# A change to a kernel

A Trainium2 kernel in raw Bass. Each change is traced through the code before it is run; then its result is given, and at the end why.

## The inputs

From the reference program:

~~~python
D_MODEL = 1024
BATCH = 1
SEQ = 512
DEPTH = 2
EPS = 1e-6
D_FF = 4 * D_MODEL
N_EVEN = (DEPTH + 1) // 2
N_ODD = DEPTH // 2
CHUNK = 128
BLOCK_Q = 128
REL_BUCKETS = 32
REL_MAX_DIST = 128
N_BIAS_HEADS = 8
SSD_D_INNER = D_MODEL
SSD_HEAD_DIM = 64
SSD_HEADS = SSD_D_INNER // SSD_HEAD_DIM
SSD_GROUPS = 4
SSD_STATE = 128
SSD_CONV = 4
SSD_CONV_CH = SSD_D_INNER + 2 * SSD_GROUPS * SSD_STATE
DIFF_HEADS = N_BIAS_HEADS
DIFF_HEAD_DIM = D_MODEL // (2 * DIFF_HEADS)
DIFF_QK = DIFF_HEADS * 2 * DIFF_HEAD_DIM
DIFF_V = DIFF_HEADS * 2 * DIFF_HEAD_DIM
EVEN_SPLITS = (SSD_D_INNER, SSD_CONV_CH, SSD_HEADS, DIFF_QK, DIFF_QK, DIFF_V)
EVEN_IN = sum(EVEN_SPLITS)
EVEN_MIX = SSD_D_INNER + DIFF_V
RET_HEADS = 4
RET_QK_DIM = 128
RET_V_DIM = 256
ROPE_BASE = 10000.0
SWA_HEADS = N_BIAS_HEADS
SWA_KV_HEADS = 2
SWA_HEAD_DIM = 64
WINDOW = 128
ODD_IN = sum(ODD_SPLITS)
ODD_MIX = RET_HEADS * RET_V_DIM + SWA_HEADS * SWA_HEAD_DIM
HEAD_DIM = 64
N_GDN = 6
N_NSA = 6
N_NSA_KV = 2
def setup_inputs(seed=0):
    out = dict(first_inputs(seed))
    for name, value in second_inputs(seed + 1).items():
        if name != "x":
            out[name + "_2"] = value
    return out
def setup_inputs(seed=0):
    import zlib
    import numpy as np
    out = dict(_drawn_inputs(seed))
    spreads = {}
    factors = {'e_conv_b': 5.192,
     'e_D': 8.0,
     'o_sinks': 8.0,
     'ln_mix_2': 6.505,
     'gdn_norm_2': 23.199,
     'nsa_pe_k_2': 8.0,
     'nsa_norm_2': 64.0,
     'sb_norm_2': 64.0,
     'ln_ffn_2': 8.0,
     'ln_ple_2': 64.0,
     'ple_norm_2': 184.601,
     'ln_final_2': 170.0,
     'nsa_pe_v_2': 8.0}
    for name, (base, spread) in spreads.items():
        noise = np.random.default_rng([zlib.crc32(name.encode()), seed]).standard_normal(out[name].shape)
        drawn = base * np.exp(spread * noise) if base else spread * noise
        out[name] = jnp.asarray(drawn.astype(out[name].dtype))
    for name, factor in factors.items():
        out[name] = (out[name] * factor).astype(out[name].dtype)
    return out
~~~

## The kernel

This version passes the check below. Parts that the changes do not touch are left out, as marked.

~~~python
from contextlib import ExitStack, contextmanager
import numpy as np
import concourse.bass as bass
from concourse import mybir
P = 128
F32 = mybir.dt.float32
F32R = mybir.dt.float32r
I32 = mybir.dt.int32
ACT = mybir.ActivationFunctionType
ALU = mybir.AluOpType
AX = mybir.AxisListType.X
D = 1024
DT = D // P
S = 512
TC = S // P
EPS = 1e-6
NEG = -1e30
COLS = 512
SLOTS = 2
DEEP = 4
# ... lines 21 to 37 left out
    for order, (program, begin, length) in enumerate(threads):
# ... lines 39 to 41 left out
        share = next(first[4], None)
# ... lines 43 to 68 left out
    def sbuf(self, name, shape):
        return self.stack.enter_context(self.k.sbuf(name, shape))
    def psum(self, name, shape):
        return self.stack.enter_context(self.k.psum(name, shape))
    def semaphores(self, lane, names):
        made = [self.stack.enter_context(self.nc.semaphore(f"{lane}_{name}")) for name in names.split()]
        self.held += made
        return made
# ... lines 77 to 144 left out
        self.at = {}
# ... lines 146 to 148 left out
    def sbuf(self, name, shape, dtype=F32):
        return self.nc.sbuf_tensor(self.unique(name), shape, dtype)
# ... lines 151 to 156 left out
def bias_window(rows, head, heads, at, width, n=S + P):
# ... lines 158 to 169 left out
    at = 2 * D
    vec_rows = scratch[:, at:at + 3 * P].rearrange("p (g n) -> p g n", g=3)
    at = 3 * D + S
    tab = scratch[0:REL_BUCKETS, at:at + HEADS + S]
    values, near = scratch[0:HEADS, at + 2 * S:at + 3 * S + P], scratch[0:HEADS, 6 * D:6 * D + BAND + P]
    at = 5 * D + S
# ... lines 176 to 180 left out
    rows = [
        (0, 0, 64, a["norm_gains"].rearrange("l n (f p) -> (l n f) p", p=P)),
        (0, 64, 64, a["e_conv_w"].rearrange("a t (f p) -> (a t f) p", p=P)),
        (1, 0, 96, a["mod_b"].rearrange("l s (f p) -> (l s f) p", p=P)),
        (1, 96, 16, a["e_conv_b"].rearrange("a (f p) -> (a f) p", p=P)),
        (1, 112, 8, a["e_ssd_norm"].rearrange("a (f p) -> (a f) p", p=P)),
# ... lines 187 to 229 left out
                nc.tensor.transpose(banks[:, 7, g * P:g * P + n], vec_rows[0:n, g, :], k.at["ident"][0:n, 0:n]).then_inc(vec_turned, 1)
# ... lines 231 to 235 left out
                    last = nc.tensor.transpose(banks[:, f % 6, c * P:(c + 1) * P], x_rows[:, c, f * P:(f + 1) * P], k.at["ident"])
# ... lines 237 to 305 left out
def modulation_lane(k, r, lane, name, a, blocks, ring, acc, time_of, taken):
    nc = k.nc
    w = modulation_rows(a)
    U, B, CHUNKS = ring.shape[1], acc.shape[1], len(blocks) * DT
# ... lines 310 to 344 left out
        for (s, part), wait in zip(blocks, done):
# ... lines 346 to 354 left out
    (scaled, hi_done, h_ready) = r.semaphores(name, "scaled hi_done h_ready")
# ... lines 356 to 423 left out
def inverse_root(k, act, out, log, total, scale, log_done, nth=1):
    nc = k.nc
    nc.scalar.activation(log, total, ACT.Ln, bias=k.at["eps"][0:log.shape[0], :], scale=scale).then_inc(log_done, 1)
    act.wait_ge(log_done, nth)
    return nc.scalar.activation(out, log, ACT.Exp, scale=-0.5)
def copy_out(nc, engine, dst, src, scale=None):
    if engine == "act":
        return nc.scalar.activation(dst, src, ACT.Copy, scale=1.0 if scale is None else scale)
# ... lines 432 to 440 left out
    (squared, stat_done, log_done, rstd_done, scaled, hi_done, h_ready) = r.semaphores(
        "input", "squared stat_done log_done rstd_done scaled hi_done h_ready")
# ... lines 443 to 482 left out
    def __init__(self, kind, load, at, width, out, chunks=(), scale=None, tile=0, func=None, moving=None, ready=(), each=()):
        self.kind, self.load, self.at, self.width, self.out = kind, load, at, width, out
        self.chunks, self.scale, self.tile, self.func, self.moving, self.ready, self.each = chunks, scale, tile, func, moving, ready, each
# ... lines 486 to 500 left out
     rows_out, feat_out) = r.semaphores(
# ... lines 502 to 508 left out
        at = part % HELD * P
# ... lines 510 to 516 left out
        before = items[users[part - HELD][-1]]
# ... lines 518 to 529 left out
    def leave(engine, m):
        item = items[m]
        if item.kind == "sums":
            step = nc.vector.tensor_tensor(item.out, view(m), item.scale, ALU.add)
        elif item.func is not None:
            step = nc.scalar.activation(item.out, view(m), item.func)
        else:
            step = copy_out(nc, engine, item.out, view(m), item.scale)
        return step.then_inc(freed[m % 2], 1)
# ... lines 539 to 647 left out
    dt, dt_a, eacs, to_end, total = (decays[:, i, :] for i in range(5))
    v, mag, u, w1, corr, neg = (tmp[:, i, :] for i in range(6))
    (rows_in, turn_done, step, neg_a, d_copied, exp_done, log_done, exact_done, dt_done, sum_done, steps_ready) = r.semaphores(
        "steps", "rows_in turn_done step neg_a d_copied exp_done log_done exact_done dt_done sum_done steps_ready")
# ... lines 652 to 664 left out
            last = nc.tensor.transpose(stat[:, c * H:(c + 1) * H], dt_t[0:H, c * P:(c + 1) * P], k.at["ident"][0:H, 0:H])
# ... lines 666 to 678 left out
        nc.scalar.activation(u, mag, ACT.Exp, scale=-1.0).then_inc(exp_done, 1)
# ... lines 680 to 720 left out
    dt, dt_a, eacs, to_end, total = (decays[:, i, :] for i in range(5))
    x_rows, x_dt, x_end, y, state = (scratch[:, i * N:(i + 1) * N].rearrange("p (h d) -> p h d", h=H) for i in range(5))
    at = 5 * N
# ... lines 724 to 768 left out
                last = nc.tensor.transpose(two(0)[:, f * P:(f + 1) * P], xbc[:, f, here(c)], k.at["ident"])
            last.then_inc(x_turned, 1)
            for g in range(G):
                last = nc.tensor.transpose(banks[:, 2, g * P:(g + 1) * P], xbc[:, DT + g, here(c)], k.at["ident"])
# ... lines 773 to 782 left out
                nc.tensor.matmul(banks[:, 4 + g % 2, :], k.at["after"], steps[:, g % 2, :, :], start=True, stop=True).then_inc(seg_done, 1)
# ... lines 784 to 812 left out
                last = nc.tensor.transpose(two(0)[:, f * P:(f + 1) * P], y[:, 2 * f:2 * f + 2, :].rearrange("p h d -> p (h d)"), k.at["ident"])
# ... lines 814 to 898 left out
BAND = 2 * P
# ... lines 900 to 906 left out
def diff_lane(k, r, lane, qT, kT, v_rows, v_ready, neg_lam, out_gain, mixT, banks, bias_kept, BEGIN, UNIT):
    nc = k.nc
    UNITS, DEEP_D = HEADS * TC, 3
    probs, attn_t = r.sbuf("diff_probs", [P, DEEP_D, 2, S]), r.sbuf("attn_t", [P, 2, S])
    bias = r.sbuf("diff_bias", [P, 2, S])
    neg_max, sums, weight = (r.sbuf(name, [P, DEEP_D, 2]) for name in ("diff_max", "diff_sums", "diff_weight"))
    sq, rstd = r.sbuf("diff_sq", [P, S]), r.sbuf("diff_rstd", [P, S])
    logits, turned, out_ps, stat = banks[:, 0:2, :], banks[:, 2, :], banks[:, 3:5, :], banks[:, 5, :]
# ... lines 915 to 920 left out
        h, qb = divmod(n, TC)
# ... lines 922 to 962 left out
                    last = nc.tensor.transpose(turned[:, b * P:(b + 1) * P], probs[:, n % DEEP_D, 0, b * P:(b + 1) * P], k.at["ident"])
# ... lines 964 to 1011 left out
    def _(act):
        steps = []
        for n in range(UNITS):
            h, qb, _, at = unit(n)
# ... lines 1016 to 1018 left out
        for time, what, n in in_time(steps):
# ... lines 1020 to 1030 left out
            elif what == "exp":
                _, _, keys, _ = unit(n)
                p = n % DEEP_D
                for m in range(2):
                    act.wait_ge(shifted, 2 * n + m + 1)
                    nc.scalar.activation(probs[:, p, m, 0:keys], probs[:, p, m, 0:keys], ACT.Exp, scale=-1.0, bias=neg_max[:, p, m:m + 1],
                                         accum_out=sums[:, p, m:m + 1]).then_inc(exp_done, 1)
# ... lines 1038 to 1047 left out
    def __init__(self, kind, source, tiles, width=COLS, rows=False, evac=None, moving=None, ready=None, pieces=1, gap=0.0, after=None, conv=None, owner=None):
        self.kind, self.source, self.tiles, self.width, self.rows = kind, source, tiles, width, rows
        self.evac, self.moving, self.ready, self.pieces, self.gap, self.after, self.conv = evac, moving, ready, pieces, gap, after, conv
# ... lines 1051 to 1076 left out
        at = begin
        before = 0
# ... lines 1079 to 1094 left out
        before = self.holder(n, q)
# ... lines 1096 to 1098 left out
def weights_lane(ch, lane):
# ... lines 1100 to 1102 left out
    def _(sp):
        for n, b in enumerate(blocks):
# ... lines 1105 to 1113 left out
            width = whole.shape[2] // b.pieces
# ... lines 1115 to 1137 left out
def up_lane(ch, lane, name, numbers, first_set, finish_dst=None, owner=None, hooks={}):
# ... lines 1139 to 1168 left out
    def _(pe):
        for i, b in enumerate(blocks):
            for q in range(b.quarters):
                hi, lo = b.held(ch.w_hi, q), b.held(ch.w_lo, q)
                for j in range(b.js):
# ... lines 1174 to 1181 left out
                    if j == 0 and q == b.quarters - 1 and i in hooks:
                        for wait in blocks[i - 1].leaves:
                            pe.wait_ge(*wait)
                        for n, item in enumerate(hooks[i]):
                            for wait in item.ready:
                                pe.wait_ge(*wait)
                            for c in range(DT):
                                total = nc.tensor.matmul(out[:, 4 - 4 * b.set, n * DT + c:n * DT + c + 1], item.moving[:, c * P:(c + 1) * P],
# ... lines 1190 to 1234 left out
    def _(dve):
        for i, b in enumerate(blocks):
            for j in range(b.js):
# ... lines 1238 to 1249 left out
                mine, ps = acc[:, b.nth % 2, j, :], bank(b, j)
# ... lines 1251 to 1317 left out
def residual_lane(ch, lane, name, last, y_done, temp, post=None, partial=None):
# ... lines 1319 to 1382 left out
    def _(pe):
        for f in range(DT):
            yield y_end(f) + 2.0
            pe.wait_ge(squared, f + 1)
            total = nc.tensor.matmul(out[:, 0, :], k.at["ones"], temp[:, f, :], start=(f == 0), stop=(f == DT - 1))
        total.then_inc(stat_done, 1)
    return ready, [built_time(f) + (2.2 if f in on_pool else 1.9) for f in range(DT)]
def chain_norm_lane(ch, lane, name, added, times, temp, stat, gain, shift=None):
    k, nc = ch.k, ch.k.nc
    T1 = times[-1] + 2.4
    (squared, stat_done, log_done, rstd_done, scaled, hi_done, h_ready) = ch.r.semaphores(
        name, "squared stat_done log_done rstd_done scaled hi_done h_ready")
# ... lines 1395 to 1412 left out
    def _(pe):
        for f in range(DT):
            yield times[f] + 1.1
            pe.wait_ge(squared, f + 1)
            total = nc.tensor.matmul(stat, k.at["ones"], temp[:, f, :], start=(f == 0), stop=(f == DT - 1))
# ... lines 1418 to 1438 left out
def even_mixer(k, a, tiles):
# ... lines 1440 to 1442 left out
    with k.sbuf("lam_cols", [P, 2]) as lam_cols, nc.semaphore("bias_kept") as bias_kept:
# ... lines 1444 to 1450 left out
def even_scan(k, a, xbc, qT, kT, scratch):
    nc = k.nc
    w = a["e_w_in"][0]
    with Region(k) as r:
# ... lines 1455 to 1463 left out
        BEGIN, PACE = 7.5, 4.1
        blocks = [(0, 2), (1, 0), (1, 1), (1, 2), (2, 0), (2, 1)]
        taken = []
        sums = modulation_lane(k, r, r.lane(0.0, 1.0), "mod", a, blocks, mod_ring, mod_acc, lambda n: 14.0 + PACE * n, taken)
# ... lines 1468 to 1477 left out
        at, placed = BEGIN, []
# ... lines 1479 to 1519 left out
        items, at = values + outs, 6.0
# ... lines 1521 to 1592 left out
def retention_lane(k, r, lane, qkT, v_rows, gT, table, table_in, gammas, rotated, banks, BEGIN, ROUND):
# ... lines 1594 to 1601 left out
    score_ps, turned, out_ps, new_ps = (banks[:, b, :] for b in range(4))
    (score_done, scored, xi_done, turn_done, kz_done, out_done, out_left, new_done, state_done, squared, stat_done, log_done, rstd_done,
     normed, gated) = r.semaphores(
# ... lines 1605 to 1629 left out
                    last = nc.tensor.transpose(turned[:, h * P:(h + 1) * P], qkT[:, H + h, here(c)], k.at["ident"])
# ... lines 1631 to 1736 left out
def window_lane(k, r, lane, a, sqT, k_dup, v_rows, mix, cos_done, banks, BEGIN, ROUND):
# ... lines 1738 to 1741 left out
    probs, probs_t = r.sbuf("probs", [P, 2, 2, TC, BAND]), r.sbuf("probs_t", [P, 2, 2, BAND])
    neg_max, gap, sums = (r.sbuf(name, [P, 2, 2, TC]) for name in ("neg_max", "sink_gap", "sums"))
    logits, turned, out_ps = banks[:, 0:2, 0:BAND], banks[:, 2, :].rearrange("p (u n) -> p u n", u=2), banks[:, 3, :]
    (first_in, band_in, sinks_in, sinks_turned, logit_done, shifted, max_done, gap_done, sink_done, exp_done, sum_done, recip_done, scaled, turn_done,
     turn_out, pv_done, left_done) = r.semaphores(
# ... lines 1747 to 1780 left out
                        last = nc.tensor.transpose(turned[:, u, b * P:(b + 1) * P], probs[:, i % 2, u, s, b * P:(b + 1) * P], k.at["ident"])
# ... lines 1782 to 1880 left out
def up_source(w, cols, width=COLS):
# ... lines 1882 to 1930 left out
def even_tail(k, a, tiles, kv_dup, sv_turned, sv_rows):
# ... lines 1932 to 1934 left out
    qkT, rows, gT, sqT = tiles[:, 0:DT, :], tiles[:, DT:2 * DT, :].rearrange("p f n -> p (f n)").rearrange("p (c n) -> p c n", c=TC), \
        tiles[:, 2 * DT:3 * DT, :], tiles[:, 28:32, :]
    def feat(dst, at, scale=None):
# ... lines 1938 to 1941 left out
        for at in (0, 64):
# ... lines 1943 to 1945 left out
    with Region(k) as r:
# ... lines 1947 to 1949 left out
        def up(col, evac, rows=False, width=COLS, gap=0.0, owner=None):
# ... lines 1951 to 1968 left out
        sub_blocks, taken = [(2, 2), (3, 0), (3, 1), (3, 2)], []
        sums = modulation_lane(k, r, r.lane(0.0, 1.0), "mod", a, sub_blocks, mod_ring, mod_acc,
# ... lines 1971 to 1996 left out
                turn = nc.tensor.transpose(ch.out[:, 3, c * P:(c + 1) * P], sv_turned[:, c * P:(c + 1) * P], k.at["ident"])
# ... lines 1998 to 2022 left out
N_GDN, N_NSA, N_SB, HD = 6, 6, 4, 64
GDN_T, NSA_T, SB_T = N_GDN // 2, N_NSA // 2, N_SB // 2
# ... lines 2025 to 2033 left out
def vector_rows(a, l):
    rows = [
# ... lines 2036 to 2046 left out
    for at, name in ((V_GN, "gdn_norm_2"), (V_NN, "nsa_norm_2"), (V_SN, "sb_norm_2")):
# ... lines 2048 to 2050 left out
def fetch_vectors_lane(k, r, lane, a, l, BEGIN):
    nc = k.nc
    rows = vector_rows(a, l)
    rows_in, = r.semaphores("next_vectors", "rows_in")
    @lane.sync
    def _(sp):
        for n, (g, at, count, col, width, src) in enumerate(rows):
            yield BEGIN + 2.0 * n
            sp.dma_start(k.vec_rows[at:at + count, g, col:col + width], src).then_inc(rows_in, 16)
    @lane.tensor
    def _(pe):
        yield BEGIN + 120.0
        pe.wait_ge(rows_in, 16 * len(rows))
def turn_vectors_lane(k, r, lane, bank):
    nc = k.nc
    used = (V_FCONV, 88, 44)
    vec_turned, vec_out = r.semaphores("vectors", "vec_turned vec_out")
# ... lines 2068 to 2086 left out
def rotary_tables_lane(k, r, lane, a, BEGIN):
# ... lines 2088 to 2098 left out
    (pos_in, step, sin_done, cos_done, signed, kept) = r.semaphores("angles", "pos_in step sin_done cos_done signed kept")
# ... lines 2100 to 2153 left out
def compress_lane(k, r, lane, a, l, k2, v2, w1, pairs_of, kc_dup, vc_rows, bank):
# ... lines 2155 to 2158 left out
    (k_in, v_in, w2_in, shifted, hid_done, pe_out, act_done, out_done, kv_out) = r.semaphores(
# ... lines 2160 to 2166 left out
    def _(sp):
        yield 0.5
        for i, name, landed in ((0, "k", k_in), (1, "v", v_in)):
            rows = layer_of(a[f"nsa_cmp_{name}_w1_2"], l).rearrange("(m p) c -> p m c", p=P)
            sp.dma_start(w1[:, i, :, :], rows).then_inc(landed, 16)
# ... lines 2172 to 2174 left out
    def _(pool):
        yield 0.0
        for i, (x, pe_at) in enumerate(((k2, V_PEK), (v2, V_PEV))):
            if i:
                pool.wait_ge(shifted, 5)
            for g in range(G):
                nc.gpsimd.tensor_copy(pairs_of[0:HD, i, g * S:(g + 1) * S], x[g][0:HD, :]).then_inc(shifted, 1)
                nc.gpsimd.tensor_copy(pairs_of[HD:P, i, g * S:(g + 1) * S - 1], x[1 - g][HD:P, 1:S]).then_inc(shifted, 1)
            pool.wait_ge(shifted, 5 * i + 4)
            nc.gpsimd.tensor_copy(pairs_of[:, i, G * S:G * S + 2 * M:2], k.vec2[:, pe_at:pe_at + M]).then_inc(shifted, 1)
    @lane.tensor
    def _(pe):
        for i, landed in ((0, k_in), (1, v_in)):
            for m in range(M):
                yield 9.0 + 6.0 * i + 0.35 * m
                if m == 0:
                    pe.wait_ge(landed, 16)
                    pe.wait_ge(shifted, 5 * i + 5)
# ... lines 2193 to 2221 left out
def compressed_lane(k, r, lane, nq, kc_dup, vc_rows, gates, bank, kv_out, mixT):
    nc = k.nc
    T, UNITS = NSA_T, NSA_T * 2 * TC
    cmp_p, cmp_col = r.sbuf("cmp_p", [P, UNITS, N_CMP]), r.sbuf("cmp_col", [P, 2, UNITS])
    cmp_t = r.sbuf("cmp_t", [P, 2 * TC, P])
    (score_done, masked, max_done, shifted, exp_done, kept, sum_done, floored, recip_done, gated, scaled, turn_done, turn_out, pv_done, pv_out) = r.semaphores(
        "compressed", "score_done masked max_done shifted exp_done kept sum_done floored recip_done gated scaled turn_done turn_out pv_done pv_out")
# ... lines 2229 to 2232 left out
    def _(pe):
        for u in range(2):
# ... lines 2235 to 2240 left out
            for t in range(T):
                g = (2 * t + u) // 3
                for qb in range(TC):
                    to = (t * TC + qb) * N_CMP
                    last = nc.tensor.matmul(bank[:, to:to + N_CMP], nq[at, t, qb * P:(qb + 1) * P], kc_dup[at, g * N_CMP:(g + 1) * N_CMP],
                                            start=True, stop=True)
            last.then_inc(score_done, 1)
        for t in range(T):
            for u in range(2):
                yield 53.0 + 7.5 * t + 2.5 * u
                if t == u == 0:
                    pe.wait_ge(scaled, 1)
# ... lines 2253 to 2255 left out
                else:
                    pe.wait_ge(turn_out, 2 * t + 1)
                for c in range(TC):
                    last = nc.tensor.transpose(bank[0:N_CMP, c * P:(c + 1) * P], cmp_p[:, (2 * t + u) * TC + c, :], k.at["ident"])
                last.then_inc(turn_done, 1)
            yield 53.0 + 7.5 * t + 5.0
            pe.wait_ge(turn_out, 2 * t + 2)
# ... lines 2263 to 2266 left out
            last.then_inc(pv_done, 1)
    @lane.vector
    def _(dve):
# ... lines 2270 to 2280 left out
        nc.vector.tensor_tensor(cmp_p[:, :, :], cmp_p[:, :, :], by_unit(col), ALU.subtract).then_inc(shifted, 1)
# ... lines 2282 to 2294 left out
        nc.vector.reciprocal(col2, col2).then_inc(recip_done, 1)
        yield 48.5
        dve.wait_ge(recip_done, 1)
        nc.vector.tensor_tensor(col.rearrange("p (g c) -> p g c", c=TC), col2.rearrange("p (g c) -> p g c", c=TC),
                                gates[:, :, 0:N_NSA].rearrange("p c h -> p h c"), ALU.mult).then_inc(gated, 1)
        yield 49.0
        dve.wait_ge(gated, 1)
        nc.vector.tensor_tensor(cmp_p[:, :, :], cmp_p[:, :, :], by_unit(col), ALU.mult).then_inc(scaled, 1)
    @lane.scalar
    def _(act):
        yield 42.0
        act.wait_ge(shifted, 1)
        nc.scalar.activation(cmp_p[:, :, :], cmp_p[:, :, :], ACT.Exp).then_inc(exp_done, 1)
        for t in range(T):
            for u in range(2):
                yield 54.4 + 7.5 * t + 2.5 * u
                act.wait_ge(turn_done, 2 * t + u + 1)
                if t:
                    act.wait_ge(pv_done, t)
                nc.scalar.activation(cmp_t[0:N_CMP, u * TC:(u + 1) * TC, :], bank[0:N_CMP, :].rearrange("p (c n) -> p c n", c=TC),
                                     ACT.Copy).then_inc(turn_out, 1)
            yield 54.4 + 7.5 * t + 5.0
            act.wait_ge(pv_done, t + 1)
            nc.scalar.activation(mixT[:, GDN_T + t, :], bank[:, :], ACT.Copy).then_inc(pv_out, 1)
    return pv_out
def sparse_lane(k, r, lane, nq, ks2, kw2, vs_rows, vw_rows, cmp_out, gates, mixT, tile_out):
# ... lines 2321 to 2332 stand in the diff
    COST += [COST[-1] + 2.5, COST[-1] + 4.0]
    def head(t, u):
        return slice(HD * u, HD * u + HD), (2 * t + u) // 3
    def share(p, x=0.0):
        return (COST[p] + x * (COST[p + 1] - COST[p])) / COST[-1]
    def width(p):
        return (pairs[p][1] + 1) * P
    @lane.tensor
    def _(pe):
        def score(p):
            t, qb, m = pairs[p]
            if p:
                pe.wait_ge(shifted, 2 * p)
            for u in range(2):
                at, g = head(t, u)
                keys = (ks2, kw2)[m][int(g != u)]
# ... lines 2349 to 2381 stand in the diff
        def maxima(p):
            for u in range(2):
                n = 2 * p + u
                dve.wait_ge(logit_done, n + 1)
                if n >= DEEP:
# ... lines 2387 to 2428 stand in the diff
            for u in range(2):
                n = 2 * p + u
                yield share(p, 0.4 + 0.2 * u)
                act.wait_ge(turn_done, n + 1)
                if n >= DEEP:
                    act.wait_ge(pv_done, n - DEEP + 1)
                nc.scalar.activation(probs_t[:, n % DEEP, 0:width(p)], turned[:, u, 0:width(p)], ACT.Copy).then_inc(turn_out, 1)
                if p + 1 < len(pairs):
                    yield share(p, 0.45 + 0.2 * u)
                    exps(p + 1, u)
def stick_lane(k, r, lane, sq, sk, sv_rows, mixT, head_out, banks, out_ps, space, items_out, pairs_done, bank_free):
    nc = k.nc
    WIDTH = [S - b * P for b in range(TC)]
    AT = [sum(WIDTH[:b]) for b in range(TC + 1)]
    N = AT[TC]
    z, soft, tmp = (space[:, i * 2 * N:(i + 1) * 2 * N].rearrange("p (u n) -> p u n", u=2) for i in range(3))
    (z_done, z_out, abs_done, exp_done, log_done, soft_done, sum_done, sum_out, weight_done, pv_done) = r.semaphores(
        "stick", "z_done z_out abs_done exp_done log_done soft_done sum_done sum_out weight_done pv_done")
    ROUNDS = N_SB + 0.6
    def share(x):
        return (x + 0.55) / ROUNDS
    def head(n):
        return slice(HD * (n % 2), HD * (n % 2) + HD), n // 2
    @lane.tensor
    def _(pe):
        def score(n):
            at, t = head(n)
            for b in range(TC):
                yield share(n - 0.55 + 0.03 * b)
# ... lines 2458 to 2464 left out
        yield share(-0.56)
# ... lines 2466 to 2468 left out
        for n in range(N_SB):
            at, t = head(n)
            for b in range(TC):
                yield share(n + 0.1 + 0.08 * b)
# ... lines 2473 to 2482 left out
            if n + 1 < N_SB:
                yield from score(n + 1)
            yield share(n + 0.75)
# ... lines 2486 to 2488 left out
            if n >= 2:
                pe.wait_ge(head_out, n - 1)
            for b in range(TC):
                last = nc.tensor.matmul(out_ps[at, b * P:S], sv_rows[:, b, n * HD:(n + 1) * HD], z[:, n % 2, AT[b]:AT[b + 1]],
                                        start=(b == 0), stop=(b == TC - 1))
            last.then_inc(pv_done, 1)
    @lane.vector
    def _(dve):
        def masked(n):
            for b in range(TC):
                yield share(n - 0.55 + 0.03 * b)
                dve.wait_ge(z_done, n * TC + b + 1)
                if n >= 2:
                    dve.wait_ge(pv_done, n - 1)
# ... lines 2503 to 2505 left out
        for n in range(N_SB):
            at, t = head(n)
            yield share(n)
            dve.wait_ge(log_done, n + 1)
            nc.vector.scalar_tensor_tensor(soft[:, n % 2, :], z[:, n % 2, :], 0.0, tmp[:, n % 2, :], ALU.max, ALU.add).then_inc(soft_done, 1)
            for b in range(TC):
                yield share(n + 0.1 + 0.08 * b)
# ... lines 2513 to 2515 left out
            if n + 1 < N_SB:
                yield from masked(n + 1)
            yield share(n + 0.85)
            dve.wait_ge(pv_done, n + 1)
            nc.vector.tensor_copy(mixT[at, GDN_T + NSA_T + t, :], out_ps[at, :]).then_inc(head_out, 1)
    @lane.scalar
    def _(act):
        def logs(n):
# ... lines 2524 to 2532 left out
            nc.scalar.activation(tmp[:, n % 2, :], tmp[:, n % 2, :], ACT.Exp, scale=-1.0).then_inc(exp_done, 1)
            yield share(n - 0.15)
# ... lines 2535 to 2537 left out
        for n in range(N_SB):
            yield share(n + 0.4)
            act.wait_ge(sum_out, n * TC + TC)
            nc.scalar.activation(z[:, n % 2, :], z[:, n % 2, :], ACT.Exp).then_inc(weight_done, 1)
            if n + 1 < N_SB:
                yield from logs(n + 1)
def head_norm_lane(k, r, lane, tiles, total_scale, banks, free_banks, space):
    nc = k.nc
    squares, log_ms, rstd = (space[:, i * 2 * S:(i + 1) * 2 * S].rearrange("p (u n) -> p u n", u=2) for i in range(3))
    gated = [j for j in range(len(tiles)) if tiles[j][2] is not None]
    (gate_done, squared, stat_done, log_done, rstd_done, normed) = r.semaphores(
        "norm", "gate_done squared stat_done log_done rstd_done normed")
    def share(x):
        return x / (len(tiles) + 1)
    @lane.scalar
    def _(act):
        for j, (x, gain, gate, ready) in enumerate(tiles):
            yield share(j)
# ... lines 2556 to 2562 left out
            yield share(j + 0.6)
# ... lines 2564 to 2568 left out
    def _(pe):
        for j in range(len(tiles)):
            yield share(j + 0.3)
# ... lines 2572 to 2578 left out
    def _(dve):
        for j, (x, gain, _, _) in enumerate(tiles):
            yield share(j + 0.9)
# ... lines 2582 to 2584 left out
    def _(pool):
        for j in gated:
            yield share(j + 0.95)
# ... lines 2588 to 2591 left out
def attention_region(k, a, l, tiles, nq, kc2, vc2, ks2, kw2, vs_rows, vw_rows, gates, sq, sk, sv_rows, gz, mixT):
    nc = k.nc
    w = layer_of(a["w_in_2"], l)
    with Region(k) as r:
        tile_out, head_out = r.semaphores("mixed", "tile_out head_out")
        stick_banks, stick_out = r.psum("stick_banks", [P, 2, S]), r.psum("stick_out", [P, S])[:, :]
# ... lines 2598 to 2602 left out
        pairs_of = mixT[:, GDN_T:DT, :].rearrange("p f n -> p (f n)")[:, 0:2 * (2 * S + CMP_LEN)].rearrange("p (i n) -> p i n", i=2)
        kc_dup, vc_rows = r.sbuf("kc_dup", [P, 2 * N_CMP]), r.sbuf("vc_rows", [P, 2, HD])
        ranges = [[(W_SQ + t * P, P)] for t in range(2 * SB_T)] + [[(W_SV + t * P, P)] for t in range(2)]
        items = [Item("feat", j, 0, P, sq[:, j, :], scale=HD ** -0.5) for j in range(SB_T)]
        items += [Item("feat", SB_T + j, 0, P, sk[:, j, :]) for j in range(SB_T)]
        items += [Item("rows", 2 * SB_T, 0, 2 * P, sv_rows[:, c:c + 2, :], (c, c + 1)) for c in (0, 2)]
        at = 4.0
        for item in items:
            if item.kind == "rows" and at < items[3].begin + items[3].length + 1.0:
                at += 3.0
            item.begin, item.length = at, 11.0
            at += item.length
        freed, _, item_done = items_lane(k, r, r.lane(0.0, 1.0), w, ranges, items, None, ring, w_hi, w_lo, stick_banks, quick=True)
        pairs_done, kv_out = compress_lane(k, r, r.lane(0.0, 1.0), a, l, kc2, vc2, w1, pairs_of, kc_dup, vc_rows, stick_out)
        cmp_out = compressed_lane(k, r, r.lane(0.0, 1.0), nq, kc_dup, vc_rows, gates, stick_out, kv_out, mixT)
        sparse = r.lane(2.0, 196.0)
        stick = r.lane(at + 2.0, 82.0)
        norms = r.lane(at + 86.0, 49.0)
        sparse_lane(k, r, sparse, nq, ks2, kw2, vs_rows, vw_rows, cmp_out, gates, mixT, tile_out)
        stick_lane(k, r, stick, sq, sk, sv_rows, mixT, head_out, stick_banks, stick_out, space, [left(freed, 4), left(freed, 5)],
                   (pairs_done, 1), (cmp_out, NSA_T))
        order = list(range(GDN_T)) + [GDN_T + NSA_T + j for j in range(SB_T)] + [GDN_T + j for j in range(NSA_T)]
# ... lines 2625 to 2631 stand in the diff
        @ahead.sync
        def _(sp):
            yield 0.0
            sp.wait_ge(pairs_done, 1)
            sp.dma_start(first_part_of(tiles), down_source(layer_of(a["w_out_2"], l), 0, 4)(0)).then_inc(next_in, 16)
        @ahead.tensor
        def _(pe):
            yield 1.0
            pe.wait_ge(next_in, 16)
        gate = r.lane(22.5, 1.0)
        @gate.scalar
        def _(act):
            nc.scalar.activation(gz[:, :, :], gz[:, :, :], ACT.Silu).then_inc(gate_done, 1)
            nc.scalar.preload_act_table_set(EXP_LN_SET)
            yield 0.0
def gdn_steps_lane(k, r, early, lane, a, l, ab, g, beta, beta_eg, to_end, gates, rows, tmp, sums, freed):
    nc = k.nc
    H = N_GDN
    n = TC * H
    rate = tmp[:, 3, 0:H]
    (rows_in, step, rate_done, exp_done, log_done, sum_done, eg_done, end_done, beta_done, steps_ready) = r.semaphores(
# ... lines 2653 to 2659 left out
    def _(sp):
        sp.dma_start(rows[:, 0, :], layer_of(a["gdn_dt_bias_2"], l).partition_broadcast(P)).then_inc(rows_in, 16)
        sp.dma_start(rows[:, 1, :], layer_of(a["gdn_a_log_2"], l).partition_broadcast(P)).then_inc(rows_in, 16)
        yield 0.0
    @lane.scalar
    def _(act):
        act.wait_ge(rows_in, 32)
        nc.scalar.activation(rate, rows[:, 1, :], ACT.Exp).then_inc(rate_done, 1)
        yield 0.2
        act.wait_ge(step, 2)
        nc.scalar.activation(mag, mag, ACT.Exp, scale=-1.0).then_inc(exp_done, 1)
# ... lines 2671 to 2674 left out
        nc.scalar.activation(eg, sums[:, 0:n], ACT.Exp).then_inc(eg_done, 1)
        nc.scalar.activation(to_end, sums[:, n:2 * n], ACT.Exp).then_inc(end_done, 1)
        nc.scalar.activation(by_pair(beta), ab[:, :, H:2 * H], ACT.Sigmoid).then_inc(beta_done, 1)
        nc.scalar.activation(gates, ab[:, :, 2 * H:2 * H + 3 * N_NSA], ACT.Sigmoid)
    @lane.vector
    def _(dve):
# ... lines 2681 to 2683 left out
        nc.vector.tensor_tensor(by_pair(v), ab[:, :, 0:H], per_head(rows[:, 0, :]), ALU.add).then_inc(step, 1)
# ... lines 2685 to 2698 left out
    def _(pe):
        yield 0.5
        pe.wait_ge(step, 4)
        nc.tensor.matmul(sums[:, 0:n], k.at["upto_64"], g, start=True, stop=True)
        nc.tensor.matmul(sums[:, n:2 * n], k.at["after_64"], g, start=True, stop=True).then_inc(sum_done, 1)
    return steps_ready
def key_norm_lane(k, r, lane, tiles, silu_done, sq, rstd, stat):
    nc = k.nc
    (squared, stat_done, log_done, rstd_done, normed) = r.semaphores("qk", "squared stat_done log_done rstd_done normed")
    N = len(tiles)
    @lane.vector
    def _(dve):
        for j in range(N + 1):
# ... lines 2712 to 2718 left out
            if j:
                x, scale = tiles[j - 1]
                dve.wait_ge(rstd_done, j)
                nc.vector.scalar_tensor_tensor(x, x, scale, rstd[:, (j - 1) % 2, :], ALU.mult, ALU.mult).then_inc(normed, 1)
# ... lines 2723 to 2740 left out
def delta_lane(k, r, lane, qkv, g, beta, beta_eg, to_end, mixT, scratch, state, banks, steps_ready, normed, silu_done, ROUND):
    nc = k.nc
    H, T, LEVELS = N_GDN, GDN_T, 5
    N = H * HD
    (zeroed, prepared, turn_done, decay_done, exp_done, run_done, rows_done, run_out, masked, tb_done, qrun_done, kk_done, kq_done,
     low_done, low_t_done, attn_done, first_done, inv_done, part_done, y_done, y_out, t_done, uw_done, uw_out, new_done, new_out,
     inter_done, grow_done, state_done, intra_done, inter_out, pass_out) = r.semaphores(
# ... lines 2748 to 2968 left out
    def _(dve):
        for c in TIMES:
# ... lines 2971 to 3019 left out
            for i in range(2):
# ... lines 3021 to 3024 left out
                for b in range(2):
                    mine = u[at, b * half:(b + 1) * half]
# ... lines 3027 to 3041 left out
            for i in range(2):
                mine = mixT[:, 0:T, tokens(c, i)]
# ... lines 3044 to 3090 left out
def second_mixer(k, a, l, tiles, gain):
    nc = k.nc
    mixT, gz, nq, kv, kv_turned = (tiles[:, at:at + n, :] for at, n in ((0, DT), (8, GDN_T), (11, NSA_T), (14, 4), (18, 4)))
    w = layer_of(a["w_in_2"], l)
    with ExitStack() as ctx:
# ... lines 3096 to 3102 left out
        vs_rows, vw_rows, ab = by_token[:, :, 0:P], by_token[:, :, P:2 * P], by_token[:, :, 2 * P:]
        sq, sk, sv_rows = sb("sb_q", [P, SB_T, S]), sb("sb_k", [P, SB_T, S]), sb("sb_v", [P, TC, N_SB * HD])
        cols = sb("gdn_cols", [P, 4, TC * N_GDN])
        gates = sb("nsa_gates", [P, TC, 3 * N_NSA])
# ... lines 3107 to 3125 left out
        with mixing as r:
# ... lines 3127 to 3133 left out
            def scratch(first, count=1):
                width = N_GDN * HD
# ... lines 3136 to 3175 left out
def layer_tail(k, a, l, tiles):
# ... lines 3177 to 3179 left out
    with Region(k) as r:
# ... lines 3181 to 3199 left out
        gates = [Block("up", up_source(w_gate, [t * COLS]), DT, moving=(k.h_hi, k.h_lo), evac=sigmoid(t), gap=0.0 if t else 8.0) for t in range(2)]
# ... lines 3201 to 3217 left out
        opening, total, closing = r.lane(0.0, 1.0), r.lane(0.0, 1.0), r.lane(0.0, 1.0)
# ... lines 3219 to 3297 left out
def output_lane(k, ch, lane, a, tiles, hidden_used, x_done):
# ... lines 3299 to 3302 left out
    parts, total, log, rstd = r.sbuf("out_parts", [P, 2, TC]), r.sbuf("out_sum", [P, TC]), r.sbuf("out_log", [P, TC]), r.sbuf("out_rstd", [P, TC])
# ... lines 3304 to 3415 left out
~~~

## The check

Each version is built for the chip and then run in the instruction-level simulator with its race detector on. The run must end, and the outputs must be finite and agree with the reference within bounds. A version can fail by a data race, a semaphore race, a deadlock, NaN or inf, wrong values, a read of memory that it has not written, or a refusal by the build. The simulator fills memory that was never written with NaN and refuses most reads of bytes that still belong to an earlier tile. The race detector takes semaphore waits and drains, with what follows from them, as order. Queue order serves between TensorE's matmuls and transposes, except in the row-tile case below; on another engine it does not order a compute instruction's write after an earlier compute instruction's read, whatever the distance. It also counts as data races, when nothing orders them, two engines on one PSUM bank and 32-partition quadrant, reads included; two matmuls from different row tiles of one tiling mode into one bank and quadrant; and two Pool instructions in which different Q7 cores both read or both write the same 16 partitions, the cores being counted from each operand's start partition. A wait on an engine's compute instruction covers its earlier compute instructions. Most reads of SBUF or PSUM bytes last written under another tensor's name are refused, padding included.

## Change 1, to the kernel above

~~~diff
--- before.py
+++ after.py
@@ -2321,12 +2321,12 @@
     nc = k.nc
     T = NSA_T
     pairs = [(t, qb, m) for t in range(T) for qb in range(TC) for m in range(2)]
-    PER_TILE = 2 * TC
+    KEPT = 2 * DEEP
     probs, probs_t = r.sbuf("sparse_probs", [P, DEEP, S]), r.sbuf("sparse_probs_t", [P, DEEP, S])
-    neg_max, sums = r.sbuf("sparse_max", [P, DEEP]), r.sbuf("sparse_sums", [P, DEEP])
+    neg_max, sums, rows = r.sbuf("sparse_max", [P, DEEP]), r.sbuf("sparse_sums", [P, KEPT]), r.sbuf("sparse_rows", [P, 2, P])
     logits, turned, out_ps = r.psum("sparse_logits", [P, 2, S]), r.psum("sparse_turned", [P, 2, S]), r.psum("sparse_out", [P, S])
-    (logit_done, shifted, exp_done, recip_done, gated, scaled, turn_done, turn_out, pv_done) = r.semaphores(
-        "sparse", "logit_done shifted exp_done recip_done gated scaled turn_done turn_out pv_done")
+    (logit_done, shifted, exp_done, recip_done, gated, turn_done, turn_out, pv_done, taken, rows_turned) = r.semaphores(
+        "sparse", "logit_done shifted exp_done recip_done gated turn_done turn_out pv_done taken rows_turned")
     COST = [0.0]
     for t, qb, m in pairs:
         COST.append(COST[-1] + 1.5 + qb)
@@ -2349,33 +2349,39 @@
                 nc.tensor.matmul(logits[:, u, 0:width(p)], nq[at, t, qb * P:(qb + 1) * P], keys[at, 0:width(p)],
                                  start=True, stop=True).then_inc(logit_done, 1)
         score(0)
-        for p in range(len(pairs) + 1):
+        for p in range(len(pairs) + 2):
             yield share(p)
             if p + 1 < len(pairs):
                 score(p + 1)
+            if p >= 2 and pairs[p - 2][2] == 1:
+                yield share(p, 0.15)
+                pe.wait_ge(taken, 2 * (p - 1))
+                nc.tensor.transpose(out_ps[:, P:2 * P], rows[:, (p // 2 - 1) % 2, :], k.at["ident"]).then_inc(rows_turned, 1)
             if p < len(pairs):
                 for u in range(2):
                     n = 2 * p + u
                     yield share(p, 0.25 + 0.1 * u)
-                    pe.wait_ge(scaled, n + 1)
+                    pe.wait_ge(exp_done, n + 1)
                     if p:
                         pe.wait_ge(turn_out, n - 1)
                     for b in range(pairs[p][1] + 1):
                         last = nc.tensor.transpose(turned[:, u, b * P:(b + 1) * P], probs[:, n % DEEP, b * P:(b + 1) * P], k.at["ident"])
                     last.then_inc(turn_done, 1)
-            if p:
+            if 1 <= p <= len(pairs):
                 t, qb, m = pairs[p - 1]
-                if t and (p - 1) % PER_TILE == 0:
-                    yield share(p, 0.45)
-                    pe.wait_ge(tile_out, t)
+                yield share(p, 0.5)
+                if p >= 2:
+                    pe.wait_ge(taken, 2 * (p - 1))
+                    if p // 2 - 1 > 0 or pairs[p - 2][2] == 1:
+                        pe.wait_ge(tile_out, (p - 2 + pairs[p - 2][2]) // 2)
                 for u in range(2):
                     n = 2 * (p - 1) + u
-                    at, g = head(t, u)
+                    g = head(t, u)[1]
                     yield share(p, 0.5 + 0.2 * u)
                     pe.wait_ge(turn_out, n + 1)
                     for b in range(qb + 1):
-                        last = nc.tensor.matmul(out_ps[at, qb * P:(qb + 1) * P], (vs_rows, vw_rows)[m][:, b, g * HD:(g + 1) * HD],
-                                                probs_t[:, n % DEEP, b * P:(b + 1) * P], start=(m == 0 and b == 0), stop=(m == 1 and b == qb))
+                        last = nc.tensor.matmul(out_ps[:, u * HD:(u + 1) * HD], probs_t[:, n % DEEP, b * P:(b + 1) * P],
+                                                (vs_rows, vw_rows)[m][:, b, g * HD:(g + 1) * HD], start=(b == 0), stop=(b == qb))
                     last.then_inc(pv_done, 1)
     @lane.vector
     def _(dve):
@@ -2387,42 +2393,62 @@
                     dve.wait_ge(turn_done, n - DEEP + 1)
                 nc.vector.tensor_tensor_reduce(probs[:, n % DEEP, 0:width(p)], logits[:, u, 0:width(p)], k.at["causal_row"][:, S - width(p):S],
                                                -1.0, 3e38, ALU.add, ALU.min, neg_max[:, n % DEEP:n % DEEP + 1]).then_inc(shifted, 1)
-        def normalize(p):
+        def scales(p):
             t, qb, m = pairs[p]
+            at = 2 * p % KEPT
+            gate = (1 + m) * N_NSA + 2 * t
+            dve.wait_ge(exp_done, 2 * p + 2)
+            nc.vector.reciprocal(sums[:, at:at + 2], sums[:, at:at + 2]).then_inc(recip_done, 1)
+            dve.wait_ge(recip_done, p + 1)
+            nc.vector.tensor_tensor(sums[:, at:at + 2], sums[:, at:at + 2], gates[:, qb, gate:gate + 2], ALU.mult).then_inc(gated, 1)
+        def take(p):
+            t, qb, m = pairs[p]
+            dve.wait_ge(gated, p + 1)
+            if m == 0 and p >= 4:
+                dve.wait_ge(rows_turned, p // 2 - 1)
+            if m == 1:
+                dve.wait_ge(taken, 2 * p)
             for u in range(2):
-                n = 2 * p + u
-                s, gate = n % DEEP, (1 + m) * N_NSA + 2 * t + u
-                at, total = probs[:, s, 0:width(p)], sums[:, s:s + 1]
-                dve.wait_ge(exp_done, n + 1)
-                nc.vector.reciprocal(total, total).then_inc(recip_done, 1)
-                dve.wait_ge(recip_done, n + 1)
-                nc.vector.tensor_tensor(total, total, gates[:, qb, gate:gate + 1], ALU.mult).then_inc(gated, 1)
-                dve.wait_ge(gated, n + 1)
-                nc.vector.tensor_scalar(at, at, total, None, ALU.mult).then_inc(scaled, 1)
-        def leave(t):
+                mine = rows[:, p // 2 % 2, u * HD:(u + 1) * HD]
+                scale = sums[:, (2 * p + u) % KEPT:(2 * p + u) % KEPT + 1]
+                dve.wait_ge(pv_done, 2 * p + u + 1)
+                if m == 0:
+                    step = nc.vector.tensor_scalar(mine, out_ps[:, u * HD:(u + 1) * HD], scale, None, ALU.mult)
+                else:
+                    step = nc.vector.scalar_tensor_tensor(mine, out_ps[:, u * HD:(u + 1) * HD], scale, mine, ALU.mult, ALU.add)
+                step.then_inc(taken, 1)
+        def leave(p):
+            t, qb, m = pairs[p]
+            mine = mixT[:, GDN_T + t, qb * P:(qb + 1) * P]
             dve.wait_ge(cmp_out, t + 1)
-            dve.wait_ge(pv_done, 2 * PER_TILE * (t + 1))
-            nc.vector.tensor_tensor(mixT[:, GDN_T + t, :], mixT[:, GDN_T + t, :], out_ps[:, :], ALU.add).then_inc(tile_out, 1)
+            dve.wait_ge(rows_turned, (p + 1) // 2)
+            nc.vector.tensor_tensor(mine, mine, out_ps[:, P:2 * P], ALU.add).then_inc(tile_out, 1)
         maxima(0)
         yield share(0, 0.1)
-        normalize(0)
-        for p in range(len(pairs) + 1):
+        scales(0)
+        for p in range(len(pairs) + 2):
             yield share(p, 0.2)
             if p + 1 < len(pairs):
                 maxima(p + 1)
+            if p >= 2 and pairs[p - 2][2] == 1:
+                yield share(p, 0.3)
+                leave(p - 2)
+            if p + 1 < len(pairs):
                 yield share(p, 0.75)
-                normalize(p + 1)
-            yield share(p, 0.95)
-            if p and p % PER_TILE == 0:
-                leave(p // PER_TILE - 1)
+                scales(p + 1)
+            if 1 <= p <= len(pairs):
+                yield share(p, 0.9)
+                take(p - 1)
     @lane.scalar
     def _(act):
         def exps(p, u):
             n = 2 * p + u
             at = probs[:, n % DEEP, 0:width(p)]
             act.wait_ge(shifted, n + 1)
+            if n >= KEPT:
+                act.wait_ge(taken, n - KEPT + 1)
             nc.scalar.activation(at, at, ACT.Exp, scale=-1.0, bias=neg_max[:, n % DEEP:n % DEEP + 1],
-                                 accum_out=sums[:, n % DEEP:n % DEEP + 1]).then_inc(exp_done, 1)
+                                 accum_out=sums[:, n % KEPT:n % KEPT + 1]).then_inc(exp_done, 1)
         for u in range(2):
             exps(0, u)
         for p in range(len(pairs)):
@@ -2625,7 +2651,7 @@
         gains = [V_GN] * GDN_T + [V_NN] * NSA_T + [V_SN] * SB_T
         gate_done = head_norm_lane(k, r, norms, [
             (mixT[:, j, :], k.vec2[:, gains[j]:gains[j] + 1], gz[:, j, :] if j < GDN_T else None,
-             (tile_out, j - GDN_T + 1) if GDN_T <= j < GDN_T + NSA_T else None) for j in order], 1.0 / HD, stick_banks, (head_out, N_SB),
+             (tile_out, TC * (j - GDN_T + 1)) if GDN_T <= j < GDN_T + NSA_T else None) for j in order], 1.0 / HD, stick_banks, (head_out, N_SB),
             space)
         ahead = r.lane(60.0, 100.0)
         next_in, = r.semaphores("ahead", "next_in")
~~~

### Trace

**1. Hunks in order.**
- Setup: `PER_TILE` becomes `KEPT = 2 * DEEP` = 8. `sums` widens from 4 to 8 columns. `rows` [P, 2, P] is new. `scaled` goes, and `taken` and `rows_turned` arrive.
- PE: the loop runs to p = 25. PV writes tokens on partitions in `out_ps[:, u*HD:(u+1)*HD]`. A new transpose writes `out_ps[:, P:2*P]`. The waits move to `exp_done`, `taken` and a finer `tile_out`.
- DVE: `normalize` becomes `scales` and `take`. `leave` now runs once per query block.
- ACT: `exps` waits on `taken` and writes `sums` modulo 8.
- Head norm: the `tile_out` threshold is multiplied by TC.

**2. Loop sizes.** `pairs` has 3·4·2 = 24 entries, p = 0..23, with m = p % 2. `COST` gains 1.5 + qb per pair, which is 24 per tile and 72 in all. The right-hand list is evaluated before the append, so 74.5 and 76 follow. That gives 27 entries, and `share(25, x)` reads `COST[26]`, so the index is in range.

**3. Slots of `sums`.** Pair p uses columns 2p % 8 and the next. For n = 8, ACT waits for `taken` >= 1, which is `take(0)` with u = 0, the last reader of column 0. For n = 47 it waits for 40, which is pair 19 with u = 1. The same columns are meant, and the wait closes the reuse.

**4. `rows`.** With m = 0 the two halves of slot p//2 % 2 are written, and with m = 1 they are read and accumulated after `taken` >= 2p. At p = 3 PE transposes slot 0 after `taken` >= 4, so takes 0 and 1 are complete. Slot 0 is rewritten by `take(4)` after `rows_turned` >= 1. Every byte of the [128, 128] slot is written before it is read.

**5. Operands.** PV has K = 128 keys, stationary `probs_t` with 128 columns and moving V with 64 columns. The output is [128 tokens, 64], within one bank. The transpose is fp32 [128, 128]. `scalar_tensor_tensor` has one PSUM tensor, one SBUF tensor and a [P, 1] scalar. `leave` has one PSUM input. All are legal. `rows` adds 1 KiB per partition; the total cannot be formed.

**6. Values.** The unscaled exponentials are multiplied by V, and each token row is then scaled by gate/sum in `take`. The tokens are on partitions, so the [P, 1] scalar fits. The transpose puts head u on partitions 64u..64u+63, as `mixT` expects. `start=(b == 0)` clears bits over the bank, but each head group closes before the next opens and no data is lost. The arithmetic holds.

**7. Does PV collide with `take` in the `out_ps` bank?** `out_ps` is [P, 512] fp32, one bank. For pair 0, `take` with u = 0 waits for `pv_done` >= 1, and DVE then reads columns 0..63. PE's u = 1 matmuls write columns 64..127 of the same bank and quadrants after `turn_out` >= 2 only. A wait on u = 0 does not cover the later u = 1. The other DVE waits before this read are `gated` 1, which comes from DVE itself, and `exp_done` up to 6, from ACT. ACT's copies for n = 2 and 3 have n < DEEP, so they carry no PV wait. The pair is unordered. The Trainium skill's PSUM page says a TensorE write and a VectorE read of one bank and quadrant at once raise a collision, even at disjoint columns. Whether they overlap in time is open: DVE first runs `scales(2)`, while in this lane PE's u = 1 follows u = 0 directly. This is a fault of order.

**8. PV against `leave`.** At p = 3, PV for pair 2 waits for `tile_out` >= 1, which is `leave(1)`. At p = 4 it waits for (2+0)//2 = 1, and at p = 5 for (3+1)//2 = 2. At p = 24 it waits for (22+0)//2 = 11. The last leave runs at p = 25, giving 12 increments. The norm's thresholds 4, 8 and 12 match them.

**9. Do the sparse waits alone form a cycle?** At p = 3 PE needs `taken` 4, from `take(1)` at the end of DVE's trip 2. That needs PV of pair 1 and `exp_done` 8. ACT reaches exps(3) after the pair 2 copies, whose transposes PE issued in trip 2. No cycle arises inside this lane.

**10. Is `cmp_out` available when `leave` asks for it?** `leave(p)` begins with `dve.wait_ge(cmp_out, t + 1)`. Before the change it first ran after `yield share(8, 0.95)` as reckoned at p = 8: `COST[8]` = 24 and the next entry is 25.5, so 25.425/76·196 + 2 is about 67.6. It now first runs after `share(3, 0.3)`: 5.5 + 0.3·2.5 = 6.25, and 6.25/76·196 + 2 is about 18.1, since `sparse = r.lane(2.0, 196.0)` is unchanged.

**11. Who raises `cmp_out`?** It is `pv_out` of `compressed_lane`, on `r.lane(0.0, 1.0)`, so its yields are on the same scale.
- ACT increments `pv_out` after `yield 54.4 + 7.5 * t + 5.0` = 59.4, behind `pv_done` 1.
- That PV waits for `turn_out` 2, which needs the transposes at 53.0.
- Those transposes wait for `pe.wait_ge(scaled, 1)`.
- `scaled` is incremented by DVE after `yield 49.0`.

**12. DVE's queue.** The merging code is largely left out, but the yields and lane begins are times on one axis, and the old 67.6 lay after 59.4. Placed by time, `leave(1)` with `cmp_out` >= 1 stands in DVE's queue at about 18.1, ahead of the `gated` and `scaled` instructions at 48.5 and 49.0. DVE is in order, so it stops there. Then `scaled` stays 0, PE stops at the transposes at 53.0, and `pv_out` stays 0. DVE's wait can never be met. Also, PE's PV for pair 2 waits for `tile_out` 1, so PE stops even earlier.

**13. Weighing.** The deadlock follows from queue order alone and does not depend on instruction times. The bank conflict of step 7 is an unordered pair that could be reported earlier, at pair 0. With the certain fault ranked first, the run is expected to stop with DVE waiting on `cmp_out`. The unordered PV and `take` of step 7 is the main alternative.

Verdict before the run: it deadlocks (chance of passing: 3 in 100).

### Result

The version failed with a data race.

~~~text
PsumBankConflict: PSUM bank conflict (core 0): DVE READ(sparse_out) and the earlier PE WRITE(sparse_out) both use PSUM bank 7, partitions 0-31, and nothing orders them: the earlier instruction is PE instruction #8672 and engine DVE is only synchronized with PE instructions through #8668.
Prior Instruction I-15870 :  PE Matmult wait:S[sparse_turn_out]>=2 out=[dt.float32@sparse_out_set+64:[[512, 128], [1, 64]]] in=[dt.float32@by_token_set:[[1144, 128], [1, 64]], dt.float32@sparse_probs_t_set+512:[[2048, 128], [1, 128]]] start_tensor_calc=True stop_tensor_calc=True tile_size=(128, 128) tile_position=(0, 0)  update:S[sparse_pv_done]++1
Current Instruction I-16841 : DVE TensorScalarPtr wait:S[sparse_pv_done]>=1 out=[dt.float32@sparse_rows_set:[[256, 128], [1, 64]]] in=[dt.float32@sparse_out_set:[[512, 128], [1, 64]], dt.float32@sparse_sums_set:[[8, 128], [1, 1]]] op0=AluOpType.mult reverse0=False op1=AluOpType.bypass reverse1=False apply_transpose=False is_tensor_scalar_addr=False is_scalar_tensor_tensor=False is_tensor_tensor_scan=False negate_second_output=False  update:S[sparse_taken]++1
~~~

## Trying a fix

Step 7: PE #8672 is head 1's PV (sparse_out+64), while DVE's `sparse_pv_done>=1` covers only head 0, through #8668, in bank 7. `take` must await both heads. Steps 10 to 12 hold too: `leave(1)` precedes `cmp_out`, so the sparse lane must begin later.

~~~diff
--- before.py
+++ after.py
@@ -2412,5 +2412,5 @@
                 mine = rows[:, p // 2 % 2, u * HD:(u + 1) * HD]
                 scale = sums[:, (2 * p + u) % KEPT:(2 * p + u) % KEPT + 1]
-                dve.wait_ge(pv_done, 2 * p + u + 1)
+                dve.wait_ge(pv_done, 2 * p + 2)
                 if m == 0:
                     step = nc.vector.tensor_scalar(mine, out_ps[:, u * HD:(u + 1) * HD], scale, None, ALU.mult)
@@ -2642,5 +2642,5 @@
         pairs_done, kv_out = compress_lane(k, r, r.lane(0.0, 1.0), a, l, kc2, vc2, w1, pairs_of, kc_dup, vc_rows, stick_out)
         cmp_out = compressed_lane(k, r, r.lane(0.0, 1.0), nq, kc_dup, vc_rows, gates, stick_out, kv_out, mixT)
-        sparse = r.lane(2.0, 196.0)
+        sparse = r.lane(57.0, 138.0)
         stick = r.lane(at + 2.0, 82.0)
         norms = r.lane(at + 86.0, 49.0)
~~~

Both PV groups now finish before either `take`, and PE's next write to the bank waits for `taken`. `leave(1)` moves to about 57 + 6.25/76·138 = 68.3, past `cmp_out` at 59.4; the last leave stands near 193.1, before the last norm at about 197.1. No space or count changes. The left-out merging and norm lines are the remaining risk, but every sparse wait has its producer at an earlier yield, so passing is likely. Chance of passing: 86 in 100.

The patched version passed the check.

The run confirms that both edits together pass, though not on a chip; it cures the bank race. The later lane, untested alone, takes away the deadlock by the printed yields, if the left-out merging places instructions by those times. Together the edits give up the sparse work before 57, and reading head 0 during head 1's PV. "every sparse wait has its producer at an earlier yield" is too wide: `score(0)`, `maxima(0)` and `exps(0)` all stand at the lane's start.

## Why change 1 failed

The deciding rule is in the check: two engines on one PSUM bank and quadrant need an order, even at disjoint columns. Before the change `leave` read the bank once per tile, after `pv_done` had reached `2 * PER_TILE * (t + 1)`, the tile's last PV, and PE waited for `tile_out` before the next tile.

The second fault's rule is queue order: an engine must not wait for a count that depends on its own later instructions. The old `leave` stood after the rise of `cmp_out`.

A chip can be harmed by the first fault. The Trainium skill's PSUM page gives `PSUM_COLLISION`, status 1004, and mostly wrong data for the colliding reader when the two accesses overlap. How often they overlap here is not run.

The trace in hindsight. Step 7 found the exact pair and called it a fault of order, but it also wrote "Whether they overlap in time is open", and step 13 ranked it below a fault "certain". The detector asks for order, not overlap, so the pair was certain too, and the stop at `cmp_out` that step 13 expected was wrong. It is also met first: DVE queues `take(0)` at `share(1, 0.9)`, ahead of `leave(1)` at `share(3, 0.3)`, and step 13 itself said that it could be reported earlier, at pair 0.

Step 7's list of DVE waits omitted `logit_done` and `turn_done`. Those PE instructions precede the PV of pair 0, so the gap stays.

The second fault, steps 10 to 12, recounts correctly from the printed yields: `leave(1)` falls at about 18.1 and `cmp_out` first rises after 59.4. It is likely a real deadlock, but no run showed it, since the conflict stopped the first simulation and the patched version has `leave(1)` at about 68.3.

To carry over. When two engines use one PSUM bank and quadrant, check that each access of the one is ordered against each access of the other, reads and disjoint columns included: either the reader's wait covers the matmul, or the matmul waits for the read. An unordered pair counts as certain for this detector when both accesses run, and of two faults in one engine's queue that engine reaches the earlier first.
